# A change to a kernel

A Trainium2 kernel in Tile. Each change is traced through the code before it is run; then its result is given, and at the end why.

## The inputs

From the reference program:

~~~python
D_MODEL = 1024
BATCH = 1
SEQ = 1024
DEPTH = 1
N_MEM = 256
RWKV_HEAD = 64
RWKV_WIDTH = D_MODEL
RWKV_HEADS = RWKV_WIDTH // RWKV_HEAD
DECAY_LORA = 64
AAA_LORA = 64
VRES_LORA = 32
RWKV_GN_EPS = 64e-5
CONV_WIDTH = D_MODEL
CONV_KERNEL = 31
LN_EPS = 1e-5
MEM_HEADS = 4
MEM_WIDTH = D_MODEL
MEM_HEAD_DIM = MEM_WIDTH // MEM_HEADS
N_BRANCH = 3
RMS_EPS = 1e-6
SHIFT_SIZES = (RWKV_WIDTH, RWKV_WIDTH, RWKV_WIDTH, DECAY_LORA, AAA_LORA)
REST_SIZES = (RWKV_WIDTH, 2 * CONV_WIDTH, CONV_WIDTH, MEM_WIDTH, MEM_WIDTH, N_BRANCH * D_MODEL)
RWKV_SHIFT = sum(SHIFT_SIZES)
N_IN = RWKV_SHIFT + sum(REST_SIZES)
kernel_name = "hybrid_rwkv7_conformer_memxattn_gated"
_first_inputs = setup_inputs
_narrow_inputs = setup_inputs
~~~

The reference program's inputs, by name, type and shape:

~~~text
x: float32 [1, 1024, 1024]
mem: float32 [1, 256, 1024]
g_norm: float32 [1, 1024]
w_in: float32 [1, 1024, 12416]
mu_shift: float32 [1, 3200]
w0: float32 [1, 1024]
w_decay_up: float32 [1, 64, 1024]
a0: float32 [1, 1024]
w_aaa_up: float32 [1, 64, 1024]
k_k: float32 [1, 1024]
k_a: float32 [1, 1024]
r_k: float32 [1, 16, 64]
gn_g: float32 [1, 1024]
gn_b: float32 [1, 1024]
w_proj_rwkv: float32 [1, 1024, 1024]
w_vres_down: float32 [0, 1024, 32]
mu_vres: float32 [0, 32]
v0: float32 [0, 1024]
w_vres_up: float32 [0, 32, 1024]
b_glu: float32 [1, 2048]
w_dw: float32 [1, 31, 1024]
b_dw: float32 [1, 1024]
ln_g: float32 [1, 1024]
ln_b: float32 [1, 1024]
w_proj_conv: float32 [1, 1024, 1024]
b_proj_conv: float32 [1, 1024]
g_mem_norm: float32 [1, 1024]
w_mem_kv: float32 [1, 1024, 2048]
w_proj_mem: float32 [1, 1024, 1024]
w_out: float32 [1, 1024, 1024]
g_final: float32 [1024]
~~~

## The kernel

This version passes the check below. Parts that the changes do not touch are left out, as marked.

~~~python
from contextlib import ExitStack
import numpy as np
import concourse.bass as bass
import concourse.tile as tile
from concourse import mybir
from concourse.masks import make_identity
from concourse._compat import with_exitstack
F32 = mybir.dt.float32
F32R = mybir.dt.float32r
AF = mybir.ActivationFunctionType
ALU = mybir.AluOpType
AX = mybir.AxisListType
PSUM = bass.MemoryType.PSUM
DRAM = bass.MemoryType.DRAM
P = 128
D = 1024
S = 1024
M = 256
KT = D // P
HS = 512
C = 64
CPH = HS // C
NG = 4
SUBW = 3
GNW = 1
CHN = 23
NR = 32 // NG
NCH = S // C
RMS_EPS = 1e-6
LN_EPS = 1e-5
GN_EPS = 64e-5
PAIR_EVERY = 34.0
TAP = 1.4
LOS = (13, 14, 15, 16, 17)
LNS = 1.4
SD1 = 16.0
SD2 = 22.0
SD3 = 10.0
DECAY_C = float(np.exp(-0.5))
T_R, T_K, T_V, T_LO, T_RG = 0, 8, 16, 24, 25
T_GA, T_GB, T_CG, T_Q, T_MG, T_M0 = 33, 41, 49, 57, 65, 73
T_PR, T_PC, T_PM, T_KM, T_VM, T_WO = 97, 105, 113, 121, 129, 137
N_WT = 145
VCOLS = {}
# ... lines 45 to 50 left out
N_VEC = _n
@with_exitstack
def hybrid_kernel(ctx: ExitStack, tc: tile.TileContext, x: bass.AP, mem: bass.AP, wt: bass.AP,
                  vecs: bass.AP, wup: bass.AP, gfin: bass.AP, out: bass.AP):
    nc = tc.nc
    act, dve, pool, pe = nc.scalar, nc.vector, nc.gpsimd, nc.tensor
    const = ctx.enter_context(tc.tile_pool(name="const", bufs=1))
    wp = ctx.enter_context(tc.tile_pool(name="wp", bufs=2))
    ps = ctx.enter_context(tc.tile_pool(name="ps", bufs=1, space=PSUM))
    dram = ctx.enter_context(tc.tile_pool(name="dram", bufs=1, space=DRAM))
    def bank(tag, bufs=1):
        return ps.tile([P, HS], F32, name=tag, tag=tag, bufs=bufs)
    ident = const.tile([P, P], F32, name="ident")
    make_identity(nc, ident)
    vec = const.tile([P, N_VEC], F32, name="vec")
    nc.scalar.dma_start(out=vec, in_=vecs)
    def vcol(name, j):
        o, w = VCOLS[name]
        return vec[:, o + j:o + j + 1]
    def vall(name):
        o, w = VCOLS[name]
        return vec[:, o:o + w]
    def derived(name, src, mul, add):
        w = src.shape[1]
        t = const.tile([P, w], F32, name=name)
        dve.tensor_scalar(out=t, in0=src, scalar1=mul, scalar2=add, op0=ALU.mult, op1=ALU.add)
        return t
# ... lines 78 to 89 left out
    nhalf = const.tile([P, 8], F32, name="nhalf")
    dve.memset(nhalf, -0.5)
    def rsqrt(out_ap, in_ap, mul, add):
        pool.tensor_scalar(out=out_ap, in0=in_ap, scalar1=mul, scalar2=add, op0=ALU.mult, op1=ALU.add)
        p0 = in_ap.shape[0]
        n = in_ap.shape[1]
        base = 0 if p0 == P else P - p0
        pool.tensor_tensor(out=out_ap, in0=out_ap, in1=nhalf[base:P, 0:n], op=ALU.pow)
    def split_sb(src, hi, lo, scale=None, eng=None):
        if scale is None:
            act.copy(hi, src)
            (eng or dve).tensor_tensor(out=lo, in0=src, in1=hi.bitcast(F32), op=ALU.subtract)
        else:
            act.activation(hi, src, AF.Copy, scale=scale)
            dve.scalar_tensor_tensor(out=lo, in0=src, scalar=scale, in1=hi.bitcast(F32),
                                     op0=ALU.mult, op1=ALU.subtract)
    class Stream:
        def __init__(self, order, pl, raw=1, parts=2):
            self.order, self.n_dma, self.n_split, self.n_use = order, 0, 0, 0
            self.pl, self.bufs = pl, (raw, parts)
            self.raw, self.parts, self.eng = {}, {}, dve
        def load(self, upto):
            while self.n_dma < min(upto, len(self.order)):
                wf = self.pl.tile([P, D], F32, name="wf", tag="wf", bufs=self.bufs[0])
                nc.sync.dma_start(out=wf, in_=wt[self.order[self.n_dma]])
                self.raw[self.n_dma] = wf
                self.n_dma += 1
        def split(self, upto):
            while self.n_split < min(upto, len(self.order)):
                self.load(self.n_split + 1)
                wh = self.pl.tile([P, D], F32R, name="wh", tag="wh", bufs=self.bufs[1])
                wl = self.pl.tile([P, D], F32R, name="wl", tag="wl", bufs=self.bufs[1])
                split_sb(self.raw.pop(self.n_split), wh, wl, eng=self.eng if self.n_split else dve)
                self.parts[self.n_split] = (wh, wl)
                self.n_split += 1
        def get(self, idx):
            n = self.n_use
            assert self.order[n] == idx, (n, idx, self.order[n])
            self.split(n + 1)
            self.n_use += 1
            self.load(n + 1 + self.bufs[0])
            return self.parts.pop(n)
        def ahead(self):
            self.split(self.n_use + 1)
            self.load(self.n_use + 1 + self.bufs[0])
# ... lines 135 to 140 left out
    for j in range(KT):
        last = j == KT - 1
        schedule.append(([("g", j)] + [fill.pop(0) for _ in range(3)] if last else [("k", j + 1), ("r", j + 1), ("g", j)],
                         [([("chain", j, 0)], 0.0, 1.0), ([("sub", j, 1)], 0.0, 0.9)]
                         + ([] if last else [([("prep", j + 1, 0)], 0.35, 1.0)])))
        schedule.append(([fill.pop(0) for _ in range(2 + last)] + ([] if last else [("v", j + 1)]),
                         [([("chain", j, 1)], 0.0, 1.0)]
                         + ([] if last else [([("sub", j + 1, 0)], 0.0, 0.9), ([("prep", j + 1, 1)], 0.1, 0.9)])))
    assert not fill
    kinds = {"lo": T_LO, "k": T_K, "r": T_R, "v": T_V, "g": T_RG, "m": T_M0}
    order = [kinds[n_] + j for lst, _ in schedule for n_, j in lst]
    def jb(name, *idx):
        return [(name, i) for i in idx]
    rest = jb("mem", 0) + jb("kv", *range(16)) + jb("q", 0) + jb("q", 1) + jb("mg", 0) + jb("mg", 1)
    for hd in range(4):
        nq = jb("q", 2 * hd + 2, 2 * hd + 3) if hd < 3 else jb("cg", 0, 1)
        nm = jb("mg", 2 * hd + 2, 2 * hd + 3) if hd < 3 else []
        rest += jb("scores", hd) + nq[:1] + jb("probs", hd) + nq[1:] + jb("att", hd) + nm
    rest += jb("cg", *range(2, 8))
# ... lines 160 to 167 left out
    kinds.update({"gb": T_GB, "ga": T_GA, "q": T_Q, "mg": T_MG, "cg": T_CG})
    order += [kinds[n_] + j for n_, j in att_jobs if n_ in kinds]
    order += [T_PM + j for j in range(KT)] + [T_PC + j for j in range(KT)] + [T_PR + j for j in range(KT)]
    stream = Stream(order, wp)
    def mm3(po, terms):
        n = 3 * len(terms)
        i = 0
        for (lh, ll, rh, rl) in terms:
            for l, r in ((lh, rh), (lh, rl), (ll, rh)):
                pe.matmul(po, lhsT=l, rhs=r, start=(i == 0), stop=(i == n - 1))
                i += 1
    o_mem_d = [dram.tile([P, S], F32, name=f"o_mem_d{j}") for j in range(KT)]
    o_rwkv_d = [dram.tile([P, S], F32, name=f"o_rwkv_d{j}") for j in range(KT)]
    y1_d = [dram.tile([P, S], F32, name=f"y1_d{j}") for j in range(KT)]
    y2_d = [dram.tile([P, S], F32, name=f"y2_d{j}") for j in range(KT)]
    cv_d = [dram.tile([P, S], F32, name=f"cv_d{j}") for j in range(KT)]
    g1_d = [dram.tile([P, S], F32, name=f"g1_d{j}") for j in range(KT)]
    g0_d = [dram.tile([P, S], F32, name=f"g0_d{j}") for j in range(KT)]
    g2_d = [dram.tile([P, S], F32, name=f"g2_d{j}") for j in range(KT)]
    sc_d = [dram.tile([P, S], F32, name=f"sc_d{j}") for j in range(KT)]
    h_stack = ExitStack()
    hp = h_stack.enter_context(tc.tile_pool(name="hp", bufs=1, side="right", reuse_waits="tile"))
    hH = hp.tile([P, KT, S], F32R, name="hH")
    hL = hp.tile([P, KT, S], F32R, name="hL")
    def g_norm(src, ntok, gname, pl, oH, oL):
        n_ = ntok // P
        per = min(4, n_)
        xt_ = []
        for t in range(n_):
            xt_.append(pl.tile([P, D], F32, name="nxt", tag="nxt", bufs=n_))
# ... lines 198 to 201 left out
        for e in range(n_ // per):
            xs = xt_[e * per:(e + 1) * per]
            ss = pl.tile([P, 4], F32, name="nss", tag="nss", bufs=2)
            rs = pl.tile([P, 4], F32, name="nrs", tag="nrs", bufs=2)
            for t in range(per):
                xt = xs[t]
                sq = pl.tile([P, D], F32, name="nsq", tag="nsq", bufs=1)
# ... lines 209 to 213 left out
            for k in range(KT):
                tp = bank(("g", "ry")[k % 2], 2)
                for t in range(per):
                    pe.transpose(tp[:, t * P:(t + 1) * P], xs[t][:, k * P:(k + 1) * P], ident)
                sl = slice(e * n, (e + 1) * n)
                act.activation(oH[:, k, sl], tp[:, :n], AF.Copy, scale=vcol(gname, k))
# ... lines 220 to 222 left out
    def g_load_o(op, src, scale, oH, oL, dt):
        for k in range(KT):
            st = op.tile([P, S], F32, name="ost", tag="ost", bufs=1)
            nc.sync.dma_start(out=st, in_=src[k])
            act.activation(oH[:, k, :], st, AF.Copy, scale=scale)
            dve.scalar_tensor_tensor(out=oL[:, k, :], in0=st, scalar=scale, in1=oH[:, k, :].bitcast(F32),
                                     op0=ALU.mult, op1=ALU.subtract)
            yield dt
    def split_tiles(op):
        return op.tile([P, KT, S], F32R, name="oH"), op.tile([P, KT, S], F32R, name="oL")
    banks = {"n": 0, "tags": ("d",)}
    def dense_bank():
        banks["n"] += 1
        return bank(banks["tags"][banks["n"] % len(banks["tags"])], 2)
    def g_dense(idx, done, rh=None, rl=None, pre=None):
        wh, wl = stream.get(idx)
        rh, rl = (hH, hL) if rh is None else (rh, rl)
        for e in range(2):
            if pre is not None:
                pre(e)
            po = dense_bank()
            sl = slice(e * HS, (e + 1) * HS)
            n = 0
            for k in range(KT):
                ks_ = slice(k * P, (k + 1) * P)
                for l, r in ((wh, rh), (wh, rl), (wl, rh)):
                    pe.matmul(po, lhsT=l[:, ks_], rhs=r[:, k, sl], start=(n == 0), stop=(n == 3 * KT - 1))
                    n += 1
                    if n % 4 == 0 and n < 3 * KT:
# ... lines 252 to 256 left out
    def seq(*gens):
        for g_ in gens:
            yield from g_
    def mix(gens, steps=60):
        live = [[g_, n, a_, b_, 0] for g_, n, a_, b_ in gens]
        for i in range(steps):
            t = (i + 1) / steps
            for it in live:
                want = (t - it[2]) / (it[3] - it[2]) * it[1]
                while it[0] is not None and it[4] < want:
                    it[4] += 1
                    if next(it[0], "end") == "end":
                        it[0] = None
        for it in live:
            if it[0] is not None:
                for _ in it[0]:
                    pass
    late = {}
    lo_gen = g_dense(T_LO, lambda e, po: late["lo"](e, po))
    with tc.tile_pool(name="prep", bufs=1, reuse_waits="tile") as pl:
# ... lines 277 to 279 left out
    with tc.tile_pool(name="rk", bufs=1, reuse_waits="tile") as rk:
        def so(par):
            return 0 if par else C
        def ko(par):
            return C if par else 0
        cmask = []
        for par in range(2):
            cm = rk.tile([P, P], F32, name=f"cmask{par}")
            dve.memset(cm, 1.0)
            for b in range(2):
                rows = slice(b * C, (b + 1) * C)
                for off, base in ((so(par), -1), (ko(par), 0)):
                    pool.affine_select(out=cm[rows, off:off + C], in_=cm[rows, off:off + C], pattern=[[1, C]],
                                       base=base, channel_multiplier=-1, compare_op=ALU.is_ge, fill=0.0)
            cmask.append(cm)
        rmask = rk.tile([P, HS], F32, name="rmask")
        dve.memset(rmask, 1.0)
        dve.memset(rmask.rearrange("p (c t) -> p c t", t=C)[:, :, 0:1], 0.0)
        bones = rk.tile([P, P], F32R, name="bones")
        tb = rk.tile([P, P], F32, name="tb", tag="t_x", bufs=2)
# ... lines 300 to 303 left out
        s0 = [rk.tile([P, P], F32, name=f"s0_{i}") for i in range(2)]
        for t in s0:
            dve.memset(t, 0.0)
        TT = rk.tile([P, 8, C], F32, name="TT")
        for r in (0, C):
            dve.memset(TT[r:r + 32, :, 32:C], 0.0)
        E1 = rk.tile([P, CPH, C + 1], F32, name="e1")
        dve.memset(E1[:, :, 0:1], 1.0)
        ud = [dram.tile([2, 2 * CPH, 32, 32], F32, name=f"ud{i}") for i in range(2)]
        wd = [dram.tile([2, 2 * CPH, 32, 32], F32, name=f"wd{i}") for i in range(2)]
        ssd = [dram.tile([2, 2, CPH, 32], F32, name=f"ssd{i}") for i in range(2)]
        def shift(po, e, ti, dst, lc):
            act.activation(dst, po, AF.Copy, scale=omm[:, ti:ti + 1])
            dve.scalar_tensor_tensor(out=dst[:, 1:HS], in0=po[:, 0:HS - 1], scalar=vcol("mu", ti),
                                     in1=dst[:, 1:HS], op0=ALU.mult, op1=ALU.add)
            if e == 0:
                act.activation(lc, po[:, HS - 1:HS], AF.Copy, scale=vcol("mu", ti))
            else:
                dve.tensor_tensor(out=dst[:, 0:1], in0=dst[:, 0:1], in1=lc, op=ALU.add)
        def ch(ap):
            return ap.rearrange("p (c t) -> p c t", t=C)
        def fl(ap):
            return ap.rearrange("p a t -> p (a t)")
        lox = rk.tile([P, 2, S], F32R, name="lox")
        KS, RS, VS, SG, LC = {}, {}, {}, {}, {}
        def done_lo(e, po):
            if e == 0:
                LC["lo"] = rk.tile([P, 1], F32, name="lc", tag="lc", bufs=4)
            lo = rk.tile([P, HS], F32, name="lo", tag="ks", bufs=2)
# ... lines 333 to 335 left out
            tmp = rk.tile([P, HS], F32, name="lot", tag="o", bufs=2).bitcast(F32R)
            up_, dn_ = slice(0, C), slice(C, P)
            act.copy(lox[up_, 0, sl], lo[up_, :])
            act.copy(tmp[dn_, :], lo[dn_, :])
            dve.tensor_tensor(out=tmp[up_, :], in0=lo[up_, :], in1=lox[up_, 0, sl].bitcast(F32), op=ALU.subtract)
            dve.tensor_tensor(out=lox[dn_, 1, sl], in0=lo[dn_, :], in1=tmp[dn_, :].bitcast(F32), op=ALU.subtract)
            nc.gpsimd.dma_start(out=lox[dn_, 0, sl], in_=tmp[up_, :])
            nc.gpsimd.dma_start(out=lox[up_, 1, sl], in_=tmp[dn_, :])
        def done_shift(store, j, base, tag, bufs):
            def f(e, po):
                if e == 0:
                    LC[tag] = rk.tile([P, 1], F32, name="lc", tag="lc", bufs=4)
                t = rk.tile([P, HS], F32, name=tag, tag=tag, bufs=bufs)
                store[j, e] = t
                shift(po, e, base + j, t, LC[tag])
            return f
        def done_sg(j):
            def f(e, po):
                th = rk.tile([P, HS], F32, name="sg", tag="sg", bufs=2)
                SG[j, e] = th
                act.activation(th, po, AF.Tanh, scale=0.5)
                dve.scalar_tensor_tensor(out=th, in0=th, scalar=1.0, in1=po, op0=ALU.add, op1=ALU.mult)
            return f
        def done_m(j):
            dst = (g0_d + g1_d + g2_d)[j]
            def f(e, po):
                t = rk.tile([P, HS], F32, name="gt", tag="o", bufs=2)
                act.activation(t, po, AF.Tanh, scale=0.5)
                nc.sync.dma_start(out=dst[:, e * HS:(e + 1) * HS], in_=t)
            return f
# ... lines 366 to 378 left out
        AR, BK, GG, PCS, LORA, RKP = {}, {}, {}, {}, {}, {}
        def head_sums(po, t):
            hi = rk.tile([P, HS], F32R, name="hsh", tag="hsh", bufs=1)
            lo = rk.tile([P, HS], F32R, name="hsl", tag="hsl", bufs=1)
            split_sb(t, hi, lo)
            pe.matmul(po, lhsT=bones, rhs=hi, start=True, stop=False)
            pe.matmul(po, lhsT=bones, rhs=lo, start=False, stop=True)
        def g_prep(j, e):
            sl = slice(e * HS, (e + 1) * HS)
            un = (2 * j + e) % 2
            if e == 0:
                wu = rk.tile([P, 2, P], F32, name="wu", tag="t_x", bufs=2)
                wuH = rk.tile([P, 2, P], F32R, name="wuH", tag="wuH", bufs=1)
                wuL = rk.tile([P, 2, P], F32R, name="wuL", tag="wuL", bufs=1)
# ... lines 393 to 397 left out
            def lora(half):
                po = bank("g", 2)
                pe.matmul(po, lhsT=wuH[:, half, :], rhs=lox[:, half, sl], start=True, stop=False)
                pe.matmul(po, lhsT=wuL[:, half, :], rhs=lox[:, half, sl], start=False, stop=True)
                return po
            po = lora(0)
            lw = rk.tile([P, HS], F32, name="lw", tag="t_lw", bufs=1)
# ... lines 405 to 408 left out
            ta = rk.tile([P, HS], F32, name="ta2", tag="t_ta", bufs=1)
# ... lines 410 to 416 left out
            pc = rk.tile([P, CPH], F32, name="pc", tag="pc", bufs=3)
# ... lines 418 to 420 left out
            kk2 = rk.tile([P, HS], F32, name="kk2", tag="t_x", bufs=2)
            act.activation(kk2, ks, AF.Square, scale=vcol("k_k", j))
            yield
            ssp = bank("g", 2)
            head_sums(ssp, kk2)
            sst = rk.tile([P, HS], F32, name="sst", tag="t_x", bufs=2)
            act.copy(sst, ssp)
            nc.sync.dma_start(out=ssd[un].rearrange("b h c t -> h c b t"),
                              in_=sst[::C].rearrange("h (c b t) -> h c b t", b=2, t=32))
            ar = rk.tile([P, CPH, 2, C], F32, name="ar", tag="ar", bufs=3)
            bk = rk.tile([P, CPH, 2, C], F32, name="bk", tag="bk", bufs=3)
            AR[j, e], BK[j, e] = ar, bk
            def half(t, par, own):
                return t[:, par::2, (so(par) if own else ko(par)) // C, :]
            def chp(ap, par):
                return ap.rearrange("p (c t) -> p c t", t=C)[:, par::2, :]
            for par in range(2):
                dve.scalar_tensor_tensor(out=half(ar, par, True), in0=chp(ks, par), scalar=nkk[:, j:j + 1],
                                         in1=E1[:, par::2, 0:C], op0=ALU.mult, op1=ALU.mult)
            yield
            u = rk.tile([P, HS], F32, name="u", tag="t_x", bufs=2)
# ... lines 442 to 445 left out
            for par in range(2):
                dve.scalar_tensor_tensor(out=half(bk, par, True), in0=chp(u, par), scalar=kkh[:, j:j + 1],
                                         in1=chp(E2, par), op0=ALU.mult, op1=ALU.mult)
            yield
            dve.tensor_tensor(out=ks, in0=ks, in1=ta, op=ALU.mult)
            for par in range(2):
                pool.tensor_tensor(out=half(bk, par, False), in0=chp(ks, par), in1=chp(E2, par), op=ALU.mult)
            yield
            rs = RS.pop((j, e))
            for par in range(2):
                pool.tensor_tensor(out=half(ar, par, False), in0=chp(rs, par), in1=E1[:, par::2, 1:C + 1], op=ALU.mult)
            dve.scalar_tensor_tensor(out=rs, in0=rs, scalar=vcol("r_k", j), in1=ks, op0=ALU.mult, op1=ALU.mult)
            RKP[j, e] = rs
            yield
            g = rk.tile([P, 2, 2, 4, P], F32, name="g", tag="g", bufs=3)
            GG[j, e] = g
            for par in range(2):
                gps = [bank("g", 2) for _ in range(2)]
                for cc in range(4):
                    c = 2 * cc + par
                    for hh in range(2):
                        rows = slice(hh * C, (hh + 1) * C)
                        pe.matmul(gps[hh][:, cc * P:(cc + 1) * P], lhsT=fl(bk[rows, c, :, :]),
                                  rhs=fl(ar[rows, c, :, :]), start=True, stop=True)
                for hh in range(2):
                    dve.tensor_tensor(out=g[:, par, hh, :, :], in0=gps[hh].rearrange("p (c t) -> p c t", t=P),
                                      in1=cmask[par][:, None, :].broadcast_to([P, 4, P]), op=ALU.mult)
                    yield
                for b in range(2):
                    rows = slice(so(par) + b * 32, so(par) + (b + 1) * 32)
                    nc.sync.dma_start(out=ud[un][b, par::2].rearrange("i s t -> s i t"),
                                      in_=g[rows, par, :, :, rows].rearrange("s h c t -> s (h c) t"))
        def g_sub(j, e):
            un = (2 * j + e) % 2
            g = GG[j, e]
            U = rk.tile([NG * 32, 32, 32], F32, name="U", tag="U", bufs=1)
            W = rk.tile([NG * 32, NR, 32], F32, name="W", tag="W")
            rb = rk.tile([NG * 32, 32], F32, name="rb", tag="rb", bufs=2)
# ... lines 484 to 491 left out
            for q in range(NG):
                ps_ = slice(q * 32, (q + 1) * 32)
                pool.tensor_copy(fl(W[ps_])[:, q::32 + NG], rb[ps_, q::NG])
            pool.tensor_tensor(out=U, in0=U, in1=rb[:, None, :].broadcast_to([NG * 32, 32, 32]), op=ALU.mult)
            yield
            tm = rk.tile([NG * 32, max(-(-(i + 1) // NG) * (31 - i) for i in range(31))], F32, name="tm", tag="tm")
# ... lines 498 to 509 left out
            wb = rk.tile([P, 8, 32], F32, name="wb", tag="wb")
            zt = rk.tile([P, 8, 32], F32, name="zt", tag="zt")
            for par in range(2):
                r0 = so(par)
                for b in range(2):
                    rows = slice(r0 + b * 32, r0 + (b + 1) * 32)
                    nc.sync.dma_start(out=wb[rows], in_=wd[un][b, par::2].rearrange("i s t -> s i t"))
            for par in range(2):
                for b in range(2):
                    rows = slice(so(par) + b * 32, so(par) + (b + 1) * 32)
                    dve.transpose(out=TT[rows, :, b * 32:(b + 1) * 32], in_=wb[rows])
            for _ in range(SUBW):
                yield
            zp = bank("tr")
            for i in range(8):
                for par in range(2):
                    r0 = so(par)
                    r1 = r0 + 32
                    pe.matmul(zp[r1:r1 + 32, i * 32:(i + 1) * 32], lhsT=g[r0:r1, par, i // 4, i % 4, r1:r1 + 32],
                              rhs=TT[r0:r1, i, 0:32], start=True, stop=True)
            for par in range(2):
                r1 = so(par) + 32
                act.copy(fl(zt[r1:r1 + 32]), zp[r1:r1 + 32, 0:256])
            yield
            zp2 = bank("tr")
            for i in range(8):
                for par in range(2):
                    r1 = so(par) + 32
                    pe.matmul(zp2[r1:r1 + 32, i * 32:(i + 1) * 32], lhsT=wb[r1:r1 + 32, i, :],
                              rhs=zt[r1:r1 + 32, i, :], start=True, stop=True)
            for par in range(2):
                r1 = so(par) + 32
                act.copy(TT[r1:r1 + 32, :, 0:32], zp2[r1:r1 + 32, 0:256].rearrange("p (i t) -> p i t", t=32))
            yield
        state = [0]
        def g_pre(j, e, q, g, bk, v, Y):
            tkp = bank("tr")
            for cc in range(4):
                pe.transpose(tkp[:, cc * P:(cc + 1) * P], fl(bk[:, q * 4 + cc, :, :]), ident)
            tk = rk.tile([P, 4, P], F32, name="tk", tag="tk", bufs=2)
            act.copy(tk, tkp.rearrange("p (c t) -> p c t", t=P))
            yield
            vtp = bank("tr")
            for cc in range(2):
                c = q * 4 + cc * 2
                pe.transpose(vtp[:, cc * P:(cc + 1) * P], v[:, c * C:(c + 2) * C], ident)
            sav = rk.tile([P, 4, P], F32, name="sav", tag="sav", bufs=2)
            for par in range(2):
                rows = slice(ko(par), ko(par) + C)
                act.copy(sav[rows, par::2, :], vtp[rows, 0:2 * P].rearrange("p (c t) -> p c t", t=P))
            yield
            zv = vtp[:, 2 * P:4 * P]
            u1 = bank("g", 2)
            uv = u1.rearrange("p (k c h t) -> p k c h t", k=2, c=2, h=2)
            for n in range(4):
                cc2, hh = n // 2, n % 2
                vsl = slice(hh * C, (hh + 1) * C)
                for par in range(2):
                    own = slice(so(par), so(par) + C)
                    oth = slice(ko(par), ko(par) + C)
                    cc = cc2 * 2 + par
                    gc = g[:, par, hh, q * 2 + cc2]
                    pe.matmul(uv[own, 0, cc2, hh, :], lhsT=TT[own, hh * 4 + q * 2 + cc2, :], rhs=tk[own, cc, vsl],
                              start=True, stop=True)
                    pe.matmul(zv[own, n * C:(n + 1) * C], lhsT=gc[oth, own], rhs=sav[oth, cc, vsl],
                              start=True, stop=True)
            for n in range(4):
                cc2, hh = n // 2, n % 2
                for par in range(2):
                    own = slice(so(par), so(par) + C)
                    oth = slice(ko(par), ko(par) + C)
                    pe.matmul(uv[own, 1, cc2, hh, :], lhsT=TT[own, hh * 4 + q * 2 + cc2, :],
                              rhs=g[own, par, hh, q * 2 + cc2, oth], start=True, stop=True)
            act.copy(fl(Y[:, q * 2:q * 2 + 2, :]), zv)
            for par in range(2):
                own = slice(so(par), so(par) + C)
                oth = slice(ko(par), ko(par) + C)
                act.copy(tk[own, par::2, :], uv[own, 0].rearrange("p c h t -> p c (h t)"))
                act.copy(g[own, par, :, q * 2:q * 2 + 2, oth], uv[own, 1].rearrange("p c h t -> p h c t"))
            yield (tk, sav)
        def g_chain(j, e):
            g, ar, bk, pc = GG.pop((j, e)), AR.pop((j, e)), BK.pop((j, e)), PCS.pop((j, e))
            v = VS.pop((j, e))
            if e == 0:
                dve.memset(s0[state[0]], 0.0)
            Y = rk.tile([P, 4, P], F32, name="Y", tag="Y", bufs=1)
            st = rk.tile([P, 4, 2, 6], F32, name="st", tag="st", bufs=1)
            pre = [g_pre(j, e, q, g, bk, v, Y) for q in range(2)]
            got = None
            for got in pre[0]:
                yield
            bp = bank("g", 2)
            head_sums(bp, RKP.pop((j, e)))
            bv = rk.tile([P, HS], F32, name="bv", tag="bv", bufs=1)
            dve.tensor_tensor(out=bv, in0=bp, in1=v, op=ALU.mult)
            for q in range(2):
                tk, sav = got
                ry = bank("ry", 2)
                for cc in range(4):
                    c = q * 4 + cc
                    par = c % 2
                    cg = e * CPH + c
                    own = slice(so(par), so(par) + C)
                    cs = slice(cc * P, (cc + 1) * P)
                    S0, S1 = s0[state[0]], s0[1 - state[0]]
                    pe.matmul(ry[:, cs], lhsT=fl(ar[:, c, :, :]), rhs=S0, start=True, stop=True)
                    dve.tensor_tensor(out=sav[own, cc, :], in0=ry[own, cs], in1=Y[own, c // 2, :], op=ALU.add)
                    if cg < NCH - 1:
                        sp = rk.tile([P, P], F32, name="sp", tag="sp", bufs=1)
                        act.activation(sp, S0, AF.Copy, scale=pc[:, c:c + 1])
                    yield
                    if cg < NCH - 1:
                        sn = bank("sas")
                        pe.matmul(sn[:, 0:P], lhsT=tk[:, cc, :], rhs=sav[:, cc, :], start=True, stop=True)
                        for hh in range(2):
                            vsl = slice(hh * C, (hh + 1) * C)
                            dve.scalar_tensor_tensor(out=S1[vsl, vsl], in0=sn[vsl, vsl], scalar=pc[vsl, c:c + 1],
                                                     in1=sp[vsl, vsl], op0=ALU.mult, op1=ALU.add)
                        state[0] = 1 - state[0]
                    if q == 0 and cc < 3:
                        got = next(pre[1])
                    yield
                yp = bank("tr")
                for n in range(4):
                    cc2, hh = n // 2, n % 2
                    for par in range(2):
                        oth = slice(ko(par), ko(par) + C)
                        pe.matmul(yp[oth, n * C:(n + 1) * C], lhsT=g[:, par, hh, q * 2 + cc2, oth],
                                  rhs=sav[:, cc2 * 2 + par, hh * C:(hh + 1) * C], start=True, stop=True)
                act.copy(fl(Y[:, q * 2:q * 2 + 2, :]), yp[:, 0:2 * P])
                yield
                ryv = ry.rearrange("p (c t) -> p c t", t=P)
                for par in range(2):
                    oth = slice(ko(par), ko(par) + C)
                    dve.tensor_tensor(out=Y[oth, q * 2:q * 2 + 2, :], in0=Y[oth, q * 2:q * 2 + 2, :],
                                      in1=ryv[oth, par::2, :], op=ALU.add)
                for c2 in range(q * 2, q * 2 + 2):
                    for hh in range(2):
                        dve.bn_stats(out=st[:, c2, hh, :], in_=Y[:, c2, hh * C:(hh + 1) * C])
                yield
            n2 = CPH
            stv = st.rearrange("p c h s -> p (c h) s")
            mn = rk.tile([P, n2], F32, name="mn", tag="mn", bufs=1)
            vr = rk.tile([P, n2], F32, name="vr", tag="vr", bufs=1)
            df = rk.tile([P, n2], F32, name="df", tag="df", bufs=1)
# ... lines 655 to 666 left out
            for _ in range(GNW):
                yield
            ytp = bank("tr")
            for c in range(4):
                pe.transpose(ytp[:, c * P:(c + 1) * P], Y[:, c, :], ident)
            o = rk.tile([P, HS], F32, name="o", tag="o", bufs=2)
            dve.scalar_tensor_tensor(out=o, in0=ytp, scalar=vcol("gn_g", j), in1=bv, op0=ALU.mult, op1=ALU.add)
# ... lines 674 to 677 left out
        def jobs(lst):
            return seq(*[tile_job(*a_) for a_ in lst])
        n_steps = {"dense": 12, "prep": 13, "sub": 20 + SUBW, "chain": CHN + 2 * GNW}
        make = {"prep": g_prep, "sub": g_sub, "chain": g_chain}
        for lst, work in schedule:
            gens = [(jobs(lst), n_steps["dense"] * len(lst), 0.0, 1.0)] if lst else []
            for w_, a_, b_ in work:
                gens.append((seq(*[make[n_](j_, e_) for n_, j_, e_ in w_]),
# ... lines 686 to 688 left out
    def background(dt):
        for lane in lanes.values():
            lane[0] = min(lane[0] + dt, 3.0) if not lane[1] else lane[0] + dt
            while lane[0] > 0 and lane[1]:
                t = next(lane[1][0], "end")
                if t == "end":
                    lane[1].pop(0)
                else:
                    lane[0] -= t
    def later(name, gen):
        lanes.setdefault(name, [0.0, []])[1].append(gen)
    def run(gen):
        for dt in gen:
            background(dt or 0.85)
    def drain(*names):
        for n_ in names or list(lanes):
            while lanes.get(n_) and lanes[n_][1]:
                for _ in lanes[n_][1].pop(0):
                    pass
    cs_stack, kv_stack, at_stack, pm_stack = ExitStack(), ExitStack(), ExitStack(), ExitStack()
    def opened(stack, name, **kw):
        return stack.enter_context(tc.tile_pool(name=name, bufs=1, reuse_waits="tile", **kw))
    cv = opened(cs_stack, "cv")
    csum = cv.tile([P, S], F32, name="csum")
    wdw = cv.tile([P, 31 * 8], F32, name="wdw")
    dve.tensor_scalar(out=wdw, in0=vall("w_dw"), scalar1=0.5, scalar2=None, op0=ALU.mult)
    UP = {}
    def done_gb(j):
        def f(e, po):
            if e == 0:
                UP[j] = cv.tile([P, 30 + S], F32, name="up", tag="up", bufs=2)
                pool.memset(UP[j][:, 0:30], 0.0)
            act.activation(UP[j][:, 30 + e * HS:30 + (e + 1) * HS], po, AF.Tanh, scale=0.5, bias=bgh[:, 8 + j:9 + j])
        return f
    def done_ga(j):
        def f(e, po):
            ta = cv.tile([P, HS], F32, name="ta", tag="ta", bufs=2)
            act.activation(ta, po, AF.Identity, bias=vcol("b_glu", j))
            u = UP[j][:, 30 + e * HS:30 + (e + 1) * HS]
            dve.scalar_tensor_tensor(out=u, in0=u, scalar=1.0, in1=ta, op0=ALU.add, op1=ALU.mult)
            if e == 1:
                later("conv", g_taps(j))
        return f
    def g_taps(j):
        up = UP.pop(j)
        ac = cv.tile([P, S], F32, name="ac", tag="ac", bufs=2)
# ... lines 735 to 741 left out
        if j == 0:
            pool.tensor_copy(csum, ac)
        else:
            pool.tensor_tensor(out=csum, in0=csum, in1=ac, op=ALU.add)
        nc.sync.dma_start(out=cv_d[j], in_=ac)
    kv = opened(kv_stack, "kv")
    kmH = kv.tile([P, KT, M], F32R, name="kmH")
    kmL = kv.tile([P, KT, M], F32R, name="kmL")
    vmH = kv.tile([P, 2, D], F32R, name="vmH")
    vmL = kv.tile([P, 2, D], F32R, name="vmL")
    mem_stack = ExitStack()
    mp = opened(mem_stack, "memT")
    mH = mp.tile([P, KT, M], F32R, name="mH")
    mL = mp.tile([P, KT, M], F32R, name="mL")
# ... lines 756 to 760 left out
    VP = []
    def g_kv(i):
        wh, wl = kv_stream.get(T_KM + i)
        if i < 8:
            po = bank("g", 2)
            mm3(po[:, :M], [(wh[:, k * P:(k + 1) * P], wl[:, k * P:(k + 1) * P], mH[:, k, :], mL[:, k, :])
                            for k in range(KT)])
            kv_stream.ahead()
            act.copy(kmH[:, i, :], po[:, :M])
            dve.tensor_tensor(out=kmL[:, i, :], in0=po[:, :M], in1=kmH[:, i, :].bitcast(F32), op=ALU.subtract)
            yield 2.6
            return
        fh, kc = (i - 8) // 4, i % 4
        if kc == 0:
            VP[:] = [bank("ry", 2) for _ in range(2)]
        for mt_ in range(2):
            ml = slice(mt_ * P, (mt_ + 1) * P)
            for u in range(2):
                k = kc * 2 + u
                wsl = slice(u * HS, (u + 1) * HS)
                for n, (l, r_) in enumerate(((mH, wh), (mH, wl), (mL, wh))):
                    pe.matmul(VP[mt_], lhsT=l[:, k, ml], rhs=r_[:, wsl],
                              start=(k == 0 and n == 0), stop=(k == KT - 1 and n == 2))
            if mt_ == 1:
                kv_stream.ahead()
            yield 1.3
        if kc == 3:
            fs = slice(fh * HS, (fh + 1) * HS)
            for mt_ in range(2):
                act.copy(vmH[:, mt_, fs], VP[mt_])
                dve.tensor_tensor(out=vmL[:, mt_, fs], in0=VP[mt_], in1=vmH[:, mt_, fs].bitcast(F32),
                                  op=ALU.subtract)
# ... lines 793 to 796 left out
    AT = {}
    def done_q(i):
        def f(e, po):
            if i % 2 == 0 and e == 0:
                AT["q"] = tuple(AT["a"].tile([P, 2, S], F32R, name=n_, tag=n_) for n_ in ("qH", "qL"))
            qH, qL = AT["q"]
            sl = slice(e * HS, (e + 1) * HS)
            act.copy(qH[:, i % 2, sl], po)
            dve.tensor_tensor(out=qL[:, i % 2, sl], in0=po, in1=qH[:, i % 2, sl].bitcast(F32), op=ALU.subtract)
        return f
    def done_mg(i):
        def f(e, po):
            if i % 2 == 0 and e == 0:
                AT["sg"] = AT["a"].tile([P, 2, S], F32, name="sg", tag="sg")
            sg = AT["sg"][:, i % 2, e * HS:(e + 1) * HS]
            act.activation(sg, po, AF.Tanh, scale=0.5)
            dve.scalar_tensor_tensor(out=sg, in0=sg, scalar=1.0, in1=po, op0=ALU.add, op1=ALU.mult)
        return f
    def done_cg(j):
        def f(e, po):
            t = cv.tile([P, HS], F32, name="cg", tag="ta", bufs=2)
            act.activation(t, po, AF.Tanh, scale=0.5)
            dve.scalar_tensor_tensor(out=t, in0=t, scalar=1.0, in1=po, op0=ALU.add, op1=ALU.mult)
            nc.sync.dma_start(out=sc_d[j][:, e * HS:(e + 1) * HS], in_=t)
        return f
    def g_scores(hd):
        at = AT["p"]
        qH, qL = AT["q"]
        pr = at.tile([P, KT, M], F32, name="pr", tag="pr")
        AT["pr"] = pr
        for t2 in range(4):
            sp = bank(("g", "ry")[t2 % 2], 2)
            for u in range(2):
                t = t2 * 2 + u
# ... lines 831 to 833 left out
            mx = at.tile([P, 2], F32, name="mx", tag="mx", bufs=2)
            sm = at.tile([P, 2], F32, name="sm", tag="sm", bufs=2)
# ... lines 836 to 844 left out
    def g_probs(hd):
        at, pr = AT["p"], AT["pr"]
        pH = at.tile([P, 2, S], F32R, name="pH", tag="pH")
        pL = at.tile([P, 2, S], F32R, name="pL", tag="pL")
        AT["ph"] = (pH, pL)
        for mt_ in range(2):
            for e in range(2):
                tp = bank(("g", "ry")[e], 2)
                for u in range(4):
                    pe.transpose(tp[:, u * P:(u + 1) * P], pr[:, e * 4 + u, mt_ * P:(mt_ + 1) * P], ident)
                sl = slice(e * HS, (e + 1) * HS)
                act.copy(pH[:, mt_, sl], tp)
                dve.tensor_tensor(out=pL[:, mt_, sl], in0=tp, in1=pH[:, mt_, sl].bitcast(F32), op=ALU.subtract)
                yield 0.5
    def g_att(hd):
        at, (pH, pL) = AT["p"], AT["ph"]
        for i in range(2):
            f0 = (2 * hd + i) * P
            for e in range(2):
                om = at.tile([P, HS], F32, name="om", tag="om", bufs=2)
                sl = slice(e * HS, (e + 1) * HS)
                po = bank(("g", "ry")[e], 2)
                mm3(po, [(vmH[:, mt_, f0:f0 + P], vmL[:, mt_, f0:f0 + P], pH[:, mt_, sl], pL[:, mt_, sl])
                         for mt_ in range(2)])
# ... lines 869 to 871 left out
    def g_mem(i):
        for _ in mnorm:
            yield 0.2
    def g_stats(mean, rstd):
        pm, ones = AT["pm"], AT["ones"]
        yield SD1
        for e in range(2):
            po = bank("ry", 2)
            pe.matmul(po, lhsT=ones, rhs=csum[:, e * HS:(e + 1) * HS], start=True, stop=True)
            act.activation(mean[:, e * HS:(e + 1) * HS], po, AF.Copy, scale=1.0 / D)
        yield 3.0
        vs = csum
        xc = {}
        for j in range(KT + 1):
            if j < KT:
                xc[j] = cv.tile([P, S], F32, name="xs", tag="ac", bufs=2)
                nc.sync.dma_start(out=xc[j], in_=cv_d[j])
            if j > 0:
# ... lines 890 to 894 left out
                if j == 1:
                    dve.tensor_copy(vs, x_)
                else:
                    pool.tensor_tensor(out=vs, in0=vs, in1=x_, op=ALU.add)
            yield 1.0
        yield SD2
        vp = bank("sas")
        for t in range(KT):
            pe.matmul(vp[:, t:t + 1], lhsT=vs[:, t * P:(t + 1) * P], rhs=ones[:, 0:1], start=True, stop=True)
        vt = pm.tile([P, KT], F32, name="vt")
        vr = pm.tile([P, KT], F32, name="vr")
# ... lines 906 to 908 left out
        for e in range(2):
            po = bank("ry", 2)
            for u in range(4):
                t = e * 4 + u
                dg = pm.tile([P, P], F32, name="dg", tag="dg", bufs=2)
                dve.tensor_scalar(out=dg, in0=ident, scalar1=vr[:, t:t + 1], scalar2=None, op0=ALU.mult)
                pe.matmul(po[:, u * P:(u + 1) * P], lhsT=ones, rhs=dg, start=True, stop=True)
            act.copy(rstd[:, e * HS:(e + 1) * HS], po)
            yield 1.0
    def g_ln(ln, mean, rstd, cH, cL):
        n = 2 * KT
        xs, sg = {}, {}
        for i in range(-2, n + 1):
            if 0 <= i + 2 < n:
                j, sl = (i + 2) // 2, slice((i + 2) % 2 * HS, ((i + 2) % 2 + 1) * HS)
                xs[i + 2] = ln.tile([P, HS], F32, name="xv", tag="xv", bufs=3)
                nc.sync.dma_start(out=xs[i + 2], in_=cv_d[j][:, sl])
            if 0 <= i + 1 < n:
                j, sl = (i + 1) // 2, slice((i + 1) % 2 * HS, ((i + 1) % 2 + 1) * HS)
                sg[i + 1] = ln.tile([P, HS], F32, name="lsg", tag="lsg", bufs=2)
                nc.sync.dma_start(out=sg[i + 1], in_=sc_d[j][:, sl])
                dve.tensor_tensor(out=xs[i + 1], in0=xs[i + 1], in1=mean[:, sl], op=ALU.subtract)
            if 0 <= i < n:
# ... lines 932 to 935 left out
                th = ln.tile([P, HS], F32, name="lth", tag="lth", bufs=2)
# ... lines 937 to 946 left out
    for n_, i_ in att_jobs:
        run(g_dense(kinds[n_] + i_, done[n_](i_)) if n_ in done else other[n_](i_))
        if (n_, i_) == ("att", 3):
# ... lines 950 to 953 left out
            mean = pm.tile([P, S], F32, name="mean")
            rstd = pm.tile([P, S], F32, name="rstd")
            AT["ones"] = pm.tile([P, P], F32, name="ones")
# ... lines 957 to 966 left out
    GY = {}
    def pre_load(pl, j, *srcs):
        def f(e):
            for n_, src in srcs:
                GY[n_, e] = pl.tile([P, HS], F32, name=n_, tag=n_, bufs=2)
                nc.sync.dma_start(out=GY[n_, e], in_=src[j][:, e * HS:(e + 1) * HS])
        return f
    def done_pm(j):
        def f(e, po):
            sl = slice(e * HS, (e + 1) * HS)
            g = GY["mg2", e]
            dve.scalar_tensor_tensor(out=g, in0=g, scalar=1.0, in1=po, op0=ALU.add, op1=ALU.mult)
            nc.sync.dma_start(out=y1_d[j][:, sl], in_=g)
        return f
# ... lines 981 to 987 left out
    def g_wo(pl, fh, hi, lo, dt):
        fs = slice(fh * HS, (fh + 1) * HS)
        for k in range(KT):
            st = w0.tile([P, HS], F32, name="wst", tag="wst", bufs=2)
            nc.sync.dma_start(out=st, in_=wt[T_WO + k][:, fs])
            split_sb(st, hi[:, k, :], lo[:, k, :])
            yield dt
    def wo_tiles(pl):
        return pl.tile([P, KT, HS], F32R, name="woH"), pl.tile([P, KT, HS], F32R, name="woL")
# ... lines 997 to 1001 left out
    def done_pc(j):
        def f(e, po):
            sl = slice(e * HS, (e + 1) * HS)
            g, yp = GY["lth", e], GY["lsg", e]
            y = ln.tile([P, HS], F32, name="y", tag="xv", bufs=3)
            act.activation(y, po, AF.Identity, bias=vcol("b_pc", j))
            dve.scalar_tensor_tensor(out=y, in0=g, scalar=1.0, in1=y, op0=ALU.add, op1=ALU.mult)
            dve.tensor_tensor(out=y, in0=y, in1=yp, op=ALU.add)
            nc.sync.dma_start(out=y2_d[j][:, sl], in_=y)
        return f
# ... lines 1012 to 1017 left out
    def done_pr(j):
        def f(e, po):
            sl = slice(e * HS, (e + 1) * HS)
            g, yp = GY["g0", e], GY["yp", e]
            dve.scalar_tensor_tensor(out=g, in0=g, scalar=1.0, in1=po, op0=ALU.add, op1=ALU.mult)
            dve.tensor_tensor(out=g, in0=g, in1=yp, op=ALU.add)
            split_sb(g, yH[:, j, sl], yL[:, j, sl], 0.5)
        return f
# ... lines 1026 to 1029 left out
    with tc.tile_pool(name="wo1", bufs=1, reuse_waits="tile") as w1:
        wo.append(wo_tiles(w1))
        gf = w1.tile([P, D], F32, name="gf")
        nc.scalar.dma_start(out=gf, in_=gfin.broadcast_to([P, D]))
        xr = []
        for t in range(KT):
            xt = w1.tile([P, D], F32, name=f"xr{t}")
            nc.scalar.dma_start(out=xt, in_=x[t * P:(t + 1) * P, :])
            xr.append(xt)
        ss = w1.tile([P, KT, 2], F32, name="fss")
        e0 = w1.tile([P, KT], F32, name="fe")
        rs = w1.tile([P, KT], F32, name="frs")
        g1 = g_wo(w1, 1, *wo[1], 0.0)
        for fh in range(2):
            fs = slice(fh * HS, (fh + 1) * HS)
            oh, ol = wo[fh]
            for t in range(KT):
# ... lines 1047 to 1051 left out
                sq = w1.tile([P, HS], F32, name="sq", tag="sq", bufs=2)
# ... lines 1053 to 1066 left out
    def a(n):
        return np.ascontiguousarray(np.asarray(inputs[n]))
    def ftiles(w):
        n = w.shape[1] // P
        return w.reshape(KT, P, n, P).transpose(2, 1, 0, 3).reshape(n, P, D)
# ... lines 1072 to 1075 left out
    rows = [a("g_norm")[0], a("g_mem_norm")[0], a("mu_shift")[0], a("w0")[0], a("a0")[0], a("k_k")[0],
            a("k_a")[0], a("r_k")[0].reshape(-1), a("gn_g")[0], a("gn_b")[0], a("b_glu")[0], a("b_dw")[0],
            a("ln_g")[0], a("ln_b")[0], a("b_proj_conv")[0], a("w_dw")[0].reshape(-1)]
# ... lines 1079 to 1081 left out
_NAMES = ["x", "mem", "wt", "vecs", "wup", "gfin"]
def kernel(**inputs):
# ... lines 1084 to 1089 left out
    for name, a in zip(_NAMES, _layout(inputs)):
        a = np.ascontiguousarray(a)
        arrays[f"in_{name}_dram"] = a
        args.append(nc.dram_tensor(f"in_{name}_dram", a.shape, _mybir.dt.from_np(a.dtype), kind="ExternalInput").ap())
    args.append(nc.dram_tensor("out_0_dram", (S, D), _mybir.dt.from_np(np.dtype("float32")), kind="ExternalOutput").ap())
# ... lines 1095 to 1099 left out
~~~

## The check

Each version is built for the chip and then run in the instruction-level simulator with its race detector on. The run must end, and the outputs must be finite and agree with the reference within bounds. A version can fail by a data race, a semaphore race, a deadlock, NaN or inf, wrong values, a read of memory that it has not written, or a refusal by the build. The simulator fills memory that was never written with NaN and refuses most reads of bytes that still belong to an earlier tile. Tile gives a tile its slot at its first write; tiles of one tag take their slots in the order in which the code first writes them, while other ready work may be reordered; a deadlock over slots is found when the kernel is built. The race detector takes semaphore waits and drains, with what follows from them, as order. Queue order serves between TensorE's matmuls and transposes, except in the row-tile case below; on another engine it does not order a compute instruction's write after an earlier compute instruction's read, whatever the distance. It also counts as data races, when nothing orders them, two engines on one PSUM bank and 32-partition quadrant, reads included; two matmuls from different row tiles of one tiling mode into one bank and quadrant; and two Pool instructions in which different Q7 cores both read or both write the same 16 partitions, the cores being counted from each operand's start partition. A wait on an engine's compute instruction covers its earlier compute instructions. Most reads of SBUF or PSUM bytes last written under another tensor's name are refused, padding included.

## Change 1, to the kernel above

~~~diff
--- before.py
+++ after.py
@@ -29,6 +29,7 @@
 RMS_EPS = 1e-6
 LN_EPS = 1e-5
 GN_EPS = 64e-5
+NOSYNC = mybir.DependencyInfo(mybir.DependencyClass.NoSync, mybir.DependencyReason.DATA)
 PAIR_EVERY = 34.0
 TAP = 1.4
 LOS = (13, 14, 15, 16, 17)
@@ -542,7 +543,7 @@
                 act.copy(TT[r1:r1 + 32, :, 0:32], zp2[r1:r1 + 32, 0:256].rearrange("p (i t) -> p i t", t=32))
             yield
         state = [0]
-        def g_pre(j, e, q, g, bk, v, Y):
+        def g_pre(j, e, q, g, bk, v):
             tkp = bank("tr")
             for cc in range(4):
                 pe.transpose(tkp[:, cc * P:(cc + 1) * P], fl(bk[:, q * 4 + cc, :, :]), ident)
@@ -558,7 +559,16 @@
                 rows = slice(ko(par), ko(par) + C)
                 act.copy(sav[rows, par::2, :], vtp[rows, 0:2 * P].rearrange("p (c t) -> p c t", t=P))
             yield
-            zv = vtp[:, 2 * P:4 * P]
+            ry = bank("ry", 2)
+            first = {}
+            def begin(own, oth, cols, **kw):
+                for rows in (own, oth):
+                    mm = pe.matmul(ry[rows, cols], lhsT=kw["lhsT"][oth, rows], rhs=kw["rhs"],
+                                   start=rows.start not in first, stop=False, skip_group_check=True)
+                    if rows.start in first:
+                        tc.add_manual_dep(mm.ins, first[rows.start].name, NOSYNC, reason="sums begun in order")
+                    else:
+                        first[rows.start] = mm.ins
             u1 = bank("g", 2)
             uv = u1.rearrange("p (k c h t) -> p k c h t", k=2, c=2, h=2)
             for n in range(4):
@@ -571,8 +581,8 @@
                     gc = g[:, par, hh, q * 2 + cc2]
                     pe.matmul(uv[own, 0, cc2, hh, :], lhsT=TT[own, hh * 4 + q * 2 + cc2, :], rhs=tk[own, cc, vsl],
                               start=True, stop=True)
-                    pe.matmul(zv[own, n * C:(n + 1) * C], lhsT=gc[oth, own], rhs=sav[oth, cc, vsl],
-                              start=True, stop=True)
+                    begin(own, oth, slice(cc * P + hh * C, cc * P + (hh + 1) * C), lhsT=gc,
+                          rhs=sav[oth, cc, vsl])
             for n in range(4):
                 cc2, hh = n // 2, n % 2
                 for par in range(2):
@@ -580,13 +590,12 @@
                     oth = slice(ko(par), ko(par) + C)
                     pe.matmul(uv[own, 1, cc2, hh, :], lhsT=TT[own, hh * 4 + q * 2 + cc2, :],
                               rhs=g[own, par, hh, q * 2 + cc2, oth], start=True, stop=True)
-            act.copy(fl(Y[:, q * 2:q * 2 + 2, :]), zv)
             for par in range(2):
                 own = slice(so(par), so(par) + C)
                 oth = slice(ko(par), ko(par) + C)
                 act.copy(tk[own, par::2, :], uv[own, 0].rearrange("p c h t -> p c (h t)"))
                 act.copy(g[own, par, :, q * 2:q * 2 + 2, oth], uv[own, 1].rearrange("p c h t -> p h c t"))
-            yield (tk, sav)
+            yield (tk, sav, ry)
         def g_chain(j, e):
             g, ar, bk, pc = GG.pop((j, e)), AR.pop((j, e)), BK.pop((j, e)), PCS.pop((j, e))
             v = VS.pop((j, e))
@@ -594,7 +603,7 @@
                 dve.memset(s0[state[0]], 0.0)
             Y = rk.tile([P, 4, P], F32, name="Y", tag="Y", bufs=1)
             st = rk.tile([P, 4, 2, 6], F32, name="st", tag="st", bufs=1)
-            pre = [g_pre(j, e, q, g, bk, v, Y) for q in range(2)]
+            pre = [g_pre(j, e, q, g, bk, v) for q in range(2)]
             got = None
             for got in pre[0]:
                 yield
@@ -603,8 +612,7 @@
             bv = rk.tile([P, HS], F32, name="bv", tag="bv", bufs=1)
             dve.tensor_tensor(out=bv, in0=bp, in1=v, op=ALU.mult)
             for q in range(2):
-                tk, sav = got
-                ry = bank("ry", 2)
+                tk, sav, ry = got
                 for cc in range(4):
                     c = q * 4 + cc
                     par = c % 2
@@ -612,8 +620,9 @@
                     own = slice(so(par), so(par) + C)
                     cs = slice(cc * P, (cc + 1) * P)
                     S0, S1 = s0[state[0]], s0[1 - state[0]]
-                    pe.matmul(ry[:, cs], lhsT=fl(ar[:, c, :, :]), rhs=S0, start=True, stop=True)
-                    dve.tensor_tensor(out=sav[own, cc, :], in0=ry[own, cs], in1=Y[own, c // 2, :], op=ALU.add)
+                    pe.matmul(ry[:, cs], lhsT=fl(ar[:, c, :, :]), rhs=S0, start=False, stop=False,
+                              skip_group_check=True)
+                    dve.tensor_copy(sav[own, cc, :], ry[own, cs])
                     if cg < NCH - 1:
                         sp = rk.tile([P, P], F32, name="sp", tag="sp", bufs=1)
                         act.activation(sp, S0, AF.Copy, scale=pc[:, c:c + 1])
@@ -629,20 +638,20 @@
                     if q == 0 and cc < 3:
                         got = next(pre[1])
                     yield
-                yp = bank("tr")
                 for n in range(4):
                     cc2, hh = n // 2, n % 2
                     for par in range(2):
+                        own = slice(so(par), so(par) + C)
                         oth = slice(ko(par), ko(par) + C)
-                        pe.matmul(yp[oth, n * C:(n + 1) * C], lhsT=g[:, par, hh, q * 2 + cc2, oth],
-                                  rhs=sav[:, cc2 * 2 + par, hh * C:(hh + 1) * C], start=True, stop=True)
-                act.copy(fl(Y[:, q * 2:q * 2 + 2, :]), yp[:, 0:2 * P])
+                        cc = cc2 * 2 + par
+                        pe.matmul(ry[oth, cc * P + hh * C:cc * P + (hh + 1) * C],
+                                  lhsT=g[own, par, hh, q * 2 + cc2, oth], rhs=sav[own, cc, hh * C:(hh + 1) * C],
+                                  start=False, stop=True, skip_group_check=True)
                 yield
                 ryv = ry.rearrange("p (c t) -> p c t", t=P)
                 for par in range(2):
                     oth = slice(ko(par), ko(par) + C)
-                    dve.tensor_tensor(out=Y[oth, q * 2:q * 2 + 2, :], in0=Y[oth, q * 2:q * 2 + 2, :],
-                                      in1=ryv[oth, par::2, :], op=ALU.add)
+                    act.copy(Y[oth, q * 2:q * 2 + 2, :], ryv[oth, par::2, :])
                 for c2 in range(q * 2, q * 2 + 2):
                     for hh in range(2):
                         dve.bn_stats(out=st[:, c2, hh, :], in_=Y[:, c2, hh * C:(hh + 1) * C])
~~~

### Trace

1. The hunks in order.
- `NOSYNC`: a constant for an ordering edge without a semaphore.
- `g_pre` loses its argument `Y`.
- `zv` (upper half of `vtp`, tag "tr") goes. `g_pre` now allocates `ry = bank("ry", 2)` and defines `begin`, which issues two matmuls into `ry[own]` and `ry[oth]`, with `start` only on the first per output half, plus NOSYNC edges.
- The `zv` matmul becomes a `begin` call on columns `cc*P+hh*C`, width 64.
- `act.copy(Y, zv)` goes; `ry` is yielded.
- `g_chain` takes `ry` from `got`.
- The `ar`·`S0` matmul gets `start=False`; the add becomes `dve.tensor_copy(sav[own, cc, :], ry[own, cs])`.
- `yp` goes; the final matmuls contract over `own` only and accumulate into `ry[oth, ...]`.
- The final add becomes `act.copy(Y[oth, ...], ryv[oth, par::2, :])`.

2. Index values. `so(0)=64`, `ko(0)=0`, `so(1)=0`, `ko(1)=64`. For par=0: own=64:128, oth=0:64. For par=1: own=0:64, oth=64:128. `ry` is [128, 512] fp32, one 2 KiB bank.

3. The `begin` loop by hand. The operands are `kw["lhsT"][oth, rows]` and `sav[oth, cc, vsl]`, so both start at partition `oth.start`, which sets the row tile; K=64, M=64, N=64.
- n=0, par=0 (cc=0, hh=0): A1 writes `ry[64:128, 0:64]`, operand rows 0:64, start=True. A2 writes `ry[0:64, 0:64]`, operand rows 0:64, start=True.
- n=0, par=1 (cc=1): B1 writes `ry[0:64, 128:192]`, operand rows 64:128, start=False. B2 writes `ry[64:128, 128:192]`, operand rows 64:128, start=False.
- n=1, par=0: columns 64:128, operand rows 0:64, both halves. n=1, par=1: columns 192:256, rows 64:128.
- n=2 (cc2=1, hh=0): columns 256:320 (cc=2) and 384:448 (cc=3).
- n=3, par=1: columns 448:512, operand rows 64:128, both halves.

4. Question: do two row tiles write one bank and quadrant? A2 runs in row tile 0 and writes quadrants 0 and 1 of `ry`. B1 runs in row tile 64 and writes quadrants 0 and 1 of the same bank. Likewise A1 (row tile 0) and B2 (row tile 64) both write quadrants 2 and 3. All four are 64x64 tiles, one tiling mode. The Trainium skill, page "PSUM — Partial Sum Buffer", states that different row tiles may not access one bank at once, that software must synchronise them, and that such writes on one bank and quadrant were measured to collide. Disjoint columns do not help, since the unit is bank and quadrant.

5. What stood there before? `zv[own, ...]` took `gc[oth, own]`: par=0 paired row tile 0 with output 64:128, par=1 paired row tile 64 with output 0:64. Among the `zv` matmuls, each quadrant of that bank saw a single row tile. `uv[own, ...]` with `TT[own, ...]` pairs each row tile with its own output half in the same way. The second trip of `for rows in (own, oth)` is what breaks this pairing.

6. Does anything order A2 before B1? Between them lies one matmul into `uv` (bank "g"), on the same engine. The edge `tc.add_manual_dep(mm.ins, first[rows.start].name, NOSYNC, ...)` ties B1 to `first[0]`, which is A2, but its class is NoSync: it fixes issue order and puts no semaphore between them. Queue order between TensorE instructions does not serve across row tiles under the check. Could a wait of B1 on another engine cover A2? B1 reads `g[64:128, 1, ...]`, written in `g_prep`, and `sav[64:128, 1, ...]`, written by `act.copy(sav[rows, par::2, :], vtp[...])`, which depends on the transposes that precede A2. Neither producer depends on A2. No reader of `ry` on another engine exists until `g_chain`. So the pair stands with queue order only, on the first call `g_pre(0, 0, 0, ...)`, and repeats at each alternation of par.

7. Could a reordering avoid it? All 16 `begin` matmuls land in the one bank. Grouping by par would still leave a par=0 write and a par=1 write on the same quadrants with no engine wait between them, because the copies that follow (`tk`, `g` from `uv`) are not inputs of these matmuls. The conflict holds on every schedule.

8. Written-bits. A1 clears the bits of quadrants 2 and 3, A2 those of quadrants 0 and 1. The PSUM page of the Trainium skill allows this idiom: a first flag on the first matmul of a bank and quadrant only, later groups on disjoint columns. The 16 matmuls cover 8 column blocks by 2 halves once each, so every element is overwritten once and its bit set. The NOSYNC edges keep the clearing matmul first. The `ar`·`S0` matmul with `start=False` then adds over `ry[:, cs]`. This part is consistent.

9. Values. `sav[own, cc]` was `ry[own] + zv`; now `ry[own, cs]` holds `gc[oth, own]ᵀ·sav[oth]` at columns `hh*C` within chunk cc, plus `ar`·`S0`: the same sum. The old `yp[oth]` contracted over all 128 rows of `g[:, par, hh, ., oth]`. Now the `oth` rows' share comes from `begin` and the `own` rows' share from the final loop. `g[oth, par, ..., oth]` is untouched by the copy into `g[own, ..., oth]`, and `sav[oth]` is not rewritten. The totals match up to rounding.

10. The final loop. par=0: operands at 64:128, output `ry[0:64]`; par=1: operands at 0:64, output `ry[64:128]`. Among themselves each quadrant sees one row tile. Each reads `sav[own, cc]`, written by the `tensor_copy` that waited on the `ar`·`S0` matmul, and that wait covers the earlier `begin` matmuls. These are ordered.

11. `Y`. Its first write is now `act.copy(Y[oth, q*2:q*2+2, :], ...)`; par=0 fills partitions 0:64, par=1 fills 64:128, before `bn_stats` reads both. Shapes: [64, 2, 128] on each side. No unwritten read remains, as the earlier read of `Y[own, c // 2, :]` is gone.

12. Slots of tag "ry", two of them. `ry` for q=0 is first written in the third step of `pre[0]`; `ry` for q=1 in the third `next(pre[1])`, at q=0, cc=2, while the first is live. That is two tiles. The next chain starts after this one is traced in full. Whether the dense jobs use "ry" in this phase depends on `banks["tags"]`, printed as `("d",)`; `tile_job` and parts of `g_chain` and `g_dense` are left out. The printed lines show no third live tile.

13. Operand legality. `tensor_copy` reads one PSUM input and writes fp32 SBUF at the same partitions. `act.copy` reads PSUM on ScalarE; the DVE and ScalarE accesses to `ry` are within one tensor, which Tile serialises by bank. Matmul outputs start at partition 0 or 64. On `skip_group_check` the Trainium skill does not say.

14. Weighing. Bits, sums, slots and `Y` coverage close. The one open fault is steps 4 to 7: `begin` sends row tile 0 and row tile 64 into the same quadrants of `ry` with only a NoSync edge and queue order between them, certain at the first `g_pre`. A build refusal is possible only through unseen builder behaviour. The forecast is a data race of the PSUM bank-conflict kind between A2 and B1.

Verdict before the run: it fails with a data race (chance of passing: 17 in 100).

### Result

The version failed with a data race.

~~~text
PsumBankConflict: PSUM bank conflict (core 0): PE WRITE(ry_1256) and the earlier PE WRITE(ry_1256) both use PSUM bank 2, partitions 0-31, and nothing orders them: the earlier instruction is PE instruction #545 and engine PE is only synchronized with PE instructions through #538. PSUM collision: two Tensor Engine matmuls from different row tiles (stationary operands at SBUF partitions 0 and 64, tiling mode 64x64) write the same PSUM bank quadrant (partitions 0-63 and 0-63) without ordering. The PE array runs different row tiles of one tiling mode concurrently; on trn2 this is NRT error 1004 (PSUM_COLLISION) at 4 or more fp32 columns per matmul and silently wrong sums at 1-2 columns.
Prior Instruction I-1260 :  PE Matmult out=[dt.float32@ry_1256_set:[[512, 64], [1, 64]]] in=[dt.float32@sav_1242_set:[[512, 64], [1, 64]], dt.float32@g_709_set:[[2048, 64], [1, 64]]] start_tensor_calc=True stop_tensor_calc=False tile_size=(64, 64) tile_position=(0, 0) 
Current Instruction I-1262 :  PE Matmult wait:S[Activation_49]>=85 out=[dt.float32@ry_1256_set+128:[[512, 64], [1, 64]]] in=[dt.float32@sav_1242_set+32896:[[512, 64], [1, 64]], dt.float32@g_709_set+132096:[[2048, 64], [1, 64]]] start_tensor_calc=False stop_tensor_calc=False tile_size=(64, 64) tile_position=(64, 0) 
~~~

## Trying a fix

Steps 4 to 6 found it: I-1260 is A2 and I-1262 is B1, both writing partitions 0-63 of ry_1256. The repair keeps only the `own` pass, gives the last product all 128 rows, and orders each `S0` product after the other half's clearing matmul, which it no longer overlaps.

~~~diff
--- before.py
+++ after.py
@@ -563,5 +563,5 @@
             first = {}
             def begin(own, oth, cols, **kw):
-                for rows in (own, oth):
+                for rows in (own,):
                     mm = pe.matmul(ry[rows, cols], lhsT=kw["lhsT"][oth, rows], rhs=kw["rhs"],
                                    start=rows.start not in first, stop=False, skip_group_check=True)
@@ -596,5 +596,5 @@
                 act.copy(tk[own, par::2, :], uv[own, 0].rearrange("p c h t -> p c (h t)"))
                 act.copy(g[own, par, :, q * 2:q * 2 + 2, oth], uv[own, 1].rearrange("p c h t -> p h c t"))
-            yield (tk, sav, ry)
+            yield (tk, sav, ry, first)
         def g_chain(j, e):
             g, ar, bk, pc = GG.pop((j, e)), AR.pop((j, e)), BK.pop((j, e)), PCS.pop((j, e))
@@ -613,5 +613,5 @@
             dve.tensor_tensor(out=bv, in0=bp, in1=v, op=ALU.mult)
             for q in range(2):
-                tk, sav, ry = got
+                tk, sav, ry, first = got
                 for cc in range(4):
                     c = q * 4 + cc
@@ -621,6 +621,7 @@
                     cs = slice(cc * P, (cc + 1) * P)
                     S0, S1 = s0[state[0]], s0[1 - state[0]]
-                    pe.matmul(ry[:, cs], lhsT=fl(ar[:, c, :, :]), rhs=S0, start=False, stop=False,
-                              skip_group_check=True)
+                    mm = pe.matmul(ry[:, cs], lhsT=fl(ar[:, c, :, :]), rhs=S0, start=False, stop=False,
+                                   skip_group_check=True)
+                    tc.add_manual_dep(mm.ins, first[ko(par)].name, NOSYNC, reason="sums begun in order")
                     dve.tensor_copy(sav[own, cc, :], ry[own, cs])
                     if cg < NCH - 1:
@@ -642,9 +643,8 @@
                     cc2, hh = n // 2, n % 2
                     for par in range(2):
-                        own = slice(so(par), so(par) + C)
                         oth = slice(ko(par), ko(par) + C)
                         cc = cc2 * 2 + par
                         pe.matmul(ry[oth, cc * P + hh * C:cc * P + (hh + 1) * C],
-                                  lhsT=g[own, par, hh, q * 2 + cc2, oth], rhs=sav[own, cc, hh * C:(hh + 1) * C],
+                                  lhsT=g[:, par, hh, q * 2 + cc2, oth], rhs=sav[:, cc, hh * C:(hh + 1) * C],
                                   start=False, stop=True, skip_group_check=True)
                 yield
~~~

Each half of `ry` now takes 64x64 writes from one row tile only, and the sums equal the kernel's. The new risk is the `S0` product: it adds on the begun `own` half and overwrites the `oth` half, whose bits are clear. That rests on the clearing matmuls coming first and on the simulator judging bits per partition. Slots of tag "ry" and left-out lines remain the other doubt. A pass is likely. Chance of passing: 77 in 100.

The patched version passed the check.

The pass confirms that one row tile per half of `ry` among the 64x64 writes ends the conflict and that the sums agree; it was not run on a chip. This is a cure. It gives up the early start of the `oth` share. The sums do not rest on bits judged per partition: each half of `ry` is two whole quadrants, so bits kept per quadrant and column give the same result. "Which it no longer overlaps" is true at `cc` 0 only: both clearing matmuls wrote columns 0:64, so the later `S0` products never overlapped them.

## Why change 1 failed

The rule comes from the message and from the Trainium skill, page "PSUM — Partial Sum Buffer", which agree: different row tiles of one tiling mode must not write one bank and quadrant unsynchronised. Before the change, `zv[own, ...]` took `gc[oth, own]`, which gave each quadrant a single row tile among these 64x64 matmuls.

A chip would be harmed if the two writes overlap: that page reports error 1004 from 4 fp32 columns per matmul, and these have 64 (not run on a chip).

The trace in hindsight. The forecast was right. Steps 3 to 6 decided it. The run also settles the doubt of steps 13 and 14: the build accepted `skip_group_check`. It settles step 12 too, which rested on left-out lines (`tile_job`, `g_dense`): the build found no deadlock over tag "ry". The second pair named in step 4, A1 and B2 on partitions 64:128, is absent from the patched version, where `begin` makes only the `own` pass. The sums of steps 8 and 9 for the failing version were not run to a comparison.

To carry over. When matmuls of 32 or 64 rows are gathered into one PSUM bank, tabulate each one's operand start partition against its output quadrants. Where different row tiles of one tiling mode write one quadrant, a semaphore wait or a drain, or what follows from them, must order the writes; a NoSync edge or TensorE queue order does not.
